# A change to a kernel

A Trainium2 kernel in Tile for eight cores. Each change is traced through the code before it is run; then its result is given, and at the end why.

## The inputs

From the reference program:

~~~python
D_MODEL = 1024
BATCH = 1
SEQ = 512
DEPTH = 2
HEAD_DIM = 64
GRID_W = 64
NEG_INF = -1e30
MLA_HEADS = 4
MLA_NOPE = 64
MLA_ROPE = 32
MLA_V = 64
Q_LORA = 256
KV_LORA = 128
ROPE_THETA = 10000.0
Q_BLOCK = 128
SWA_HEADS = 4
SWA_KV_HEADS = 2
SWA_HALF = 128
NA_HEADS = 4
NA_KH_MAX = 8
NA_KW = 16
DIL_CONFIGS = ((128, 1), (512, 4), (2048, 16))
DIL_GROUPS = 3
DIL_HEADS = 4
T5_BUCKETS = 32
T5_MAX_DIST = 1024
T5_HEADS = SWA_HEADS + DIL_GROUPS * DIL_HEADS
N_BRANCH = 4
BRANCH_W = 256
D_FF = 4 * D_MODEL
PLE_DIM = 256
SPLIT_WIDTHS = (Q_LORA, KV_LORA, MLA_ROPE,
                SWA_HEADS * HEAD_DIM, SWA_KV_HEADS * HEAD_DIM, SWA_KV_HEADS * HEAD_DIM,
                3 * NA_HEADS * HEAD_DIM, 3 * DIL_GROUPS * DIL_HEADS * HEAD_DIM,
                N_BRANCH * D_MODEL)
IN_COLS = sum(SPLIT_WIDTHS)
kernel_name = 'hybrid_gated_parallel_encoder'
_drawn_inputs = setup_float32
def setup_float32(seed: int = 0) -> dict:
    key = jax.random.key(0)
    ks = jax.random.split(key, 22)
    beta = (8 * DEPTH) ** -0.25
    def nrm(k, shape, scale):
        return jax.random.normal(k, shape, jnp.float32) * scale
    L = DEPTH
    return {
        'x': nrm(ks[0], (BATCH, SEQ, D_MODEL), 1.0),
        'p': nrm(ks[1], (DEPTH, BATCH, SEQ, PLE_DIM), 1.0),
        'ln_emb_g': 1.0 + nrm(ks[2], (D_MODEL,), 0.02),
        'ln_emb_b': nrm(ks[3], (D_MODEL,), 0.02),
        'rel_bias': nrm(ks[4], (T5_BUCKETS, T5_HEADS), 0.2),
        'w_in': nrm(ks[5], (L, D_MODEL, IN_COLS), D_MODEL ** -0.5),
        'mla_q_norm': 1.0 + nrm(ks[6], (L, Q_LORA), 0.02),
        'mla_w_uq': nrm(ks[7], (L, Q_LORA, MLA_HEADS * (MLA_NOPE + MLA_ROPE)), Q_LORA ** -0.5),
        'mla_kv_norm': 1.0 + nrm(ks[8], (L, KV_LORA), 0.02),
        'mla_w_ukv': nrm(ks[9], (L, KV_LORA, MLA_HEADS * (MLA_NOPE + MLA_V)), KV_LORA ** -0.5),
        'swa_sink': nrm(ks[10], (L, SWA_HEADS), 1.0),
        'na_rpb': nrm(ks[11], (L, NA_HEADS, 2 * NA_KH_MAX - 1, 2 * NA_KW - 1), 0.2),
        'w_branch': nrm(ks[12], (L, N_BRANCH, BRANCH_W, D_MODEL), BRANCH_W ** -0.5),
        'w_out': nrm(ks[13], (L, D_MODEL, D_MODEL), beta * D_MODEL ** -0.5),
        'ln1_g': 1.0 + nrm(ks[14], (L, D_MODEL), 0.02),
        'ln1_b': nrm(ks[15], (L, D_MODEL), 0.02),
        'w_ff1': nrm(ks[16], (L, D_MODEL, D_FF), beta * D_MODEL ** -0.5),
        'w_ff2': nrm(ks[17], (L, D_FF, D_MODEL), beta * D_FF ** -0.5),
        'w_ple': nrm(ks[18], (L, PLE_DIM, D_MODEL), beta * PLE_DIM ** -0.5),
        'w_ple_gate': nrm(ks[19], (L, D_MODEL, D_MODEL), D_MODEL ** -0.5),
        'ln2_g': 1.0 + nrm(ks[20], (L, D_MODEL), 0.02),
        'ln2_b': nrm(ks[21], (L, D_MODEL), 0.02),
    }
def setup_float32(seed=0):
    import zlib
    import numpy as np
    out = dict(_drawn_inputs(seed))
    spreads = {}
    factors = {'ln_emb_g': 2.865,
     'ln_emb_b': 2.749,
     'rel_bias': 8.0,
     'mla_q_norm': 8.0,
     'mla_kv_norm': 8.0,
     'swa_sink': 64.0,
     'na_rpb': 7.831}
    for name, (base, spread) in spreads.items():
        noise = np.random.default_rng([zlib.crc32(name.encode()), seed]).standard_normal(out[name].shape)
        drawn = base * np.exp(spread * noise) if base else spread * noise
        out[name] = jnp.asarray(drawn.astype(out[name].dtype))
    for name, factor in factors.items():
        out[name] = (out[name] * factor).astype(out[name].dtype)
    return out
def setup_inputs():
    return {k: jnp.asarray(v).astype(jnp.bfloat16) for k, v in setup_float32(0).items()}
~~~

## The kernel

This version passes the check below. Parts that the changes do not touch are left out, as marked.

~~~python
import numpy as np
from concourse import bass, mybir
BF = mybir.dt.bfloat16
F32 = mybir.dt.float32
F16 = mybir.dt.float16
ALU = mybir.AluOpType
ACT = mybir.ActivationFunctionType
AX = mybir.AxisListType
G8 = [list(range(8))]
C8 = ("core_a", "core_b", "hbm")
ALPHA = 4.0 ** 0.25
NEG = -1e30
def input_shard_spec():
    return {
        "x": (None, C8, None),
        "w_branch": (None, None, None, C8),
        "w_ff1": (None, None, C8),
        "w_ff2": (None, C8, None),
        "w_ple": (None, None, C8),
        "w_ple_gate": (None, None, C8),
    }
def _bf16(a):
    import ml_dtypes
    return np.ascontiguousarray(a).astype(ml_dtypes.bfloat16)
def _bucket(rel):
    n = np.abs(rel)
    big = 8 + (np.log(np.maximum(n, 1).astype(np.float32) / np.float32(8)) / np.float32(np.log(128.0)) * np.float32(8)).astype(np.int32)
    big = np.minimum(big, 15)
    return np.where(rel > 0, 16, 0) + np.where(n < 8, n, big)
def _tables():
    x = np.arange(1024)
    d = x - 511
    bk = _bucket(d)
    oh = np.zeros((2, 33, 3, 1024), np.float32)
    always = np.ones(1024, bool)
    ok = {
        (0, 0): None,
        (0, 1): np.abs(d) <= 128,
        (0, 2): None,
        (1, 0): (d % 4 == 0) & (np.abs(d) <= 256),
        (1, 1): np.abs(d) <= 64,
        (1, 2): (d % 16 == 0) & (np.abs(d) <= 1024),
    }
    for (p, s), m in ok.items():
        if m is None:
            oh[p, 32, s, :] = 0.0 if s == 0 else NEG
            continue
        oh[p, 32, s, ~m] = NEG
        for b in range(32):
            oh[p, b, s, m & (bk == b) & always] = 1.0
    c = np.arange(64)
    st = np.clip(c - 8, 0, 48)
    okc = (c[None, :] >= st[:, None]) & (c[None, :] < st[:, None] + 16)
    nm = np.where(okc, 0.0, NEG)
    na = np.zeros((2, 128, 512), np.float32)
    na[0] = np.tile(nm, (2, 8))
    fl = np.zeros((8, 128, 8), np.float32)
    for r in range(8):
        a = 1.0 - (r % 2)
        b = 1.0 - a
        fl[r, :, 0] = a
        fl[r, :, 1] = b
        fl[r, :, 2] = b * 0.125
        fl[r, :, 3] = a * (96.0 ** -0.5)
        fl[r, :, 4] = NEG * a
        fl[r, :, 5] = NEG * b
    inv = (np.float32(10000.0) ** (-np.arange(16, dtype=np.float32) / np.float32(16))).astype(np.float32)
    ang = np.arange(512, dtype=np.float32)[None, :] * inv[:, None]
    co, si = np.cos(ang), np.sin(ang)
    cs = np.concatenate([co, co, -si, si], 0)
    eye = np.eye(128)
    mk = np.zeros((128, 4, 128), np.float32)
    eu = np.zeros((128, 3, 128), np.float32)
    for part in range(2):
        for i in range(4):
            for u in range(3):
                mk[part * 12 + i * 3 + u, i, :] = -1.0
                eu[part * 12 + i * 3 + u, u, :] = 1.0
    cst = np.concatenate([eye, eye[::-1], mk.reshape(128, 512), eu.reshape(128, 384)], 1)
    return oh, na, fl, cs, cst
def kernel(tc, ins, outs):
    nc = tc.nc
    out = outs[0]
    oh_np, na_np, fl_np, cs_np, eye_np = _tables()
    oh_d = nc.inline_tensor(_bf16(oh_np.reshape(2, 33, 3072)), name="tbl_oh")
    na_d = nc.inline_tensor(_bf16(na_np), name="tbl_na")
    fl_d = nc.inline_tensor(fl_np, name="tbl_fl")
    cs_d = nc.inline_tensor(np.ascontiguousarray(cs_np.astype(np.float32)), name="tbl_cs")
    eye_d = nc.inline_tensor(_bf16(eye_np), name="tbl_eye")
    tq_d = nc.dram_tensor("toep", [8, 1024], BF)
    pid = nc.sync.partition_id()
    par = nc.sync.snap(pid % 2)
    hh = nc.sync.snap(pid // 2)
    h64 = nc.sync.snap(hh * 64)
    hp64 = nc.sync.snap((hh // 2) * 64)
    def B(v, lo, hi):
        return v.with_bounds(min_val=lo, max_val=hi)
    def sel(a, b):
        return nc.sync.snap(B(a + par * B(b - a, -8000, 8000), 0, 7900))
    offs = {}
# ... lines 101 to 110 left out
    with contextlib.ExitStack() as es:
        cp = es.enter_context(tc.sbuf_pool(name="const", bufs=1))
        wp = es.enter_context(tc.sbuf_pool(name="wts", bufs=1))
        ap = es.enter_context(tc.sbuf_pool(name="acts", bufs=1))
        tp = es.enter_context(tc.sbuf_pool(name="tmp", bufs=2))
        pp = es.enter_context(tc.psum_pool(name="ps", bufs=1))
        def psum(tag, shape=(128, 512), dt=F32):
            return pp.tile(list(shape), dt, tag=tag, name=tag, bufs={"m": 2, "s": 3, "o": 2, "g": 1}[tag])
        dma = nc.sync.dma_start
        adma = nc.scalar.dma_start
        V, S, T = nc.vector, nc.scalar, nc.tensor
        SYNC = mybir.DependencyInfo(mybir.DependencyClass.Sync, mybir.DependencyReason.DATA)
        def ldma(out, in_, after=None):
            d = nc.sync.dma_start(out=out, in_=in_)
            if after is not None:
                tc.add_manual_dep(d.ins, after.ins.name, SYNC, reason="hold the load back")
            return d
        def allgather(dst, src, pattern="R p f -> S p R f"):
            with tc.collective(replica_groups=G8, shared_outs=[dst], sems=1) as cc:
                (recv,) = cc.sems
                inc = cc.remote_dma_broadcast_einops(dst, src, remote_sem=recv, repeat=pattern)
                cc.wait_inc(recv, inc, acquire=[dst])
        def alltoall(dst, src, pattern="R p S f -> S p R f"):
            with tc.collective(replica_groups=G8, shared_outs=[dst], sems=1) as cc:
                (recv,) = cc.sems
                inc = cc.remote_dma_broadcast_einops(dst, src, remote_sem=recv, rearrange=pattern)
                cc.wait_inc(recv, inc, acquire=[dst])
        xt = ap.tile([64, 1024], BF, name="xt", tag="bigD")
        dma(xt[:], ins["x"][0, :, :])
        cst_b = cp.tile([128, 1152], BF, name="cst_b")
        adma(cst_b[:, 0:256], eye_d[:, 0:256])
        I, J = cst_b[:, 0:128], cst_b[:, 128:256]
        mmask = cst_b[:, 256:768]
        EU = [cst_b[:, 768 + 128 * u : 896 + 128 * u] for u in range(3)]
        lnrE = cp.tile([16, 128], BF, name="lnrE")
        for j, nm in enumerate(("ln_emb_g", "ln_emb_b")):
            adma(lnrE[8 * j : 8 * j + 8, :], ins[nm][:].rearrange("(a b) -> a b", b=128))
        scr = cp.tile([128, 8], F32, name="scr")
        nc.gpsimd.memset(scr[:], 1.0)
        def warm(func, after=None):
            S.activation(scr[0:1, 0:1], scr[0:1, 1:2] if after is None else after, func, scale=0.0)
        warm(ACT.Sqrt)
        fl = cp.tile([128, 8], F32, name="fl")
        adma(fl[:], fl_d[bass.ds(nc.scalar.partition_id(), 1), :, :].rearrange("o p f -> (o p) f"))
        fA, fB, fB8, fS, penA, penB = (fl[:, i : i + 1] for i in range(6))
        adma(cst_b[:, 256:1152], eye_d[:, 256:1152])
        lnr = cp.tile([64, 128], BF, name="lnr")
        for j, nm in enumerate(("ln1_g", "ln1_b", "ln2_g", "ln2_b")):
            adma(lnr[16 * j : 16 * j + 16, :], ins[nm][:, :].rearrange("l (a b) -> (l a) b", b=128))
        ones = cp.tile([128, 128], BF, name="ones")
        nc.gpsimd.memset(ones[:], 1.0)
        onem = cp.tile([128, 128], BF, name="onem")
        nc.gpsimd.memset(onem[:], 1.0 / 1024)
        W = []
        for l in range(2):
# ... lines 166 to 169 left out
            ):
                w[nm] = wp.tile(shp, BF, name=f"w{nm}{l}")
            W.append(w)
        def wcols(l, off, n):
            return ins["w_in"][l, :, bass.ds(off, n)].rearrange("(k p) c -> p k c", p=128)
        def load_x(l, after=None):
            w = W[l]
            w["x"] = wp.tile([128, 8, 448], BF, name=f"wx{l}", tag="wx")
            ldma(w["x"][:, :, 0:416], ins["w_in"][l, :, 0:416].rearrange("(k p) c -> p k c", p=128), after)
            nc.gpsimd.tensor_copy(w["x"][:, :, 416:432], w["x"][:, :, 400:416])
            nc.gpsimd.tensor_copy(w["x"][:, :, 432:448], w["x"][:, :, 384:400])
        def load_proj(l, after=None):
            w = W[l]
            for nm, n in (("qk0", 128), ("q", 128), ("k", 128), ("v", 192)):
                w[nm] = wp.tile([128, 8, n], BF, name=f"w{nm}{l}", tag=f"w{nm}")
            for nm, parts in (("q", ("q1", "q2")), ("k", ("k1", "k2")), ("qk0", ("q0", "k0")), ("v", ("v0", "v1", "v2"))):
                for j, o in enumerate(parts):
                    ldma(w[nm][:, :, j * 64 : j * 64 + 64], wcols(l, offs[o], 64), after)
        def load_mla(l, after=None):
            w = W[l]
            ldma(w["gq"][:], ins["mla_q_norm"][l, :].rearrange("(k p) -> p k", p=128), after)
            ldma(w["gkv"][:], ins["mla_kv_norm"][l, :].rearrange("(k p) -> p k", p=128), after)
            ldma(w["uq"][:, :, 0:96], ins["mla_w_uq"][l, :, bass.ds(hh * 96, 96)].rearrange("(k p) c -> p k c", p=128), after)
            nc.gpsimd.tensor_copy(w["uq"][:, :, 96:112], w["uq"][:, :, 80:96])
            nc.gpsimd.tensor_copy(w["uq"][:, :, 112:128], w["uq"][:, :, 64:80])
            ldma(w["ukv"][:], ins["mla_w_ukv"][l, :, bass.ds(hh * 128, 128)], after)
            nc.gpsimd.tensor_scalar(w["uq"][:], w["uq"][:], fA, None, op0=ALU.mult)
            nc.gpsimd.tensor_scalar(w["ukv"][:, 0:64], w["ukv"][:, 0:64], fA, None, op0=ALU.mult)
        def load_gates(l, after=None):
            W[l]["g"] = wp.tile([128, 8, 4, 128], BF, name=f"wg{l}", tag="wg")
            for n in range(4):
                ldma(W[l]["g"][:, :, n, :], wcols(l, pid * 128 + (4000 + 1024 * n), 128), after)
        def load_br(l, after=None):
            wb = ins["w_branch"]
            for n, (half, slot) in enumerate(((0, 0), (1, 0), (0, 1), (0, 2))):
                ldma(W[l]["br"][half * 64 : half * 64 + 64, slot, :, :], wb[l, n, :, :].rearrange("(h p) c -> p h c", p=64), after)
        def load_o(l, after=None):
            W[l]["o"] = wp.tile([128, 8, 1024], BF, name=f"wo{l}", tag="wo")
            for j in range(2):
                ldma(W[l]["o"][:, 4 * j : 4 * j + 4, :], ins["w_out"][l, 512 * j : 512 * j + 512, :].rearrange("(k p) c -> p k c", p=128), after)
        def load_ff(l, after1=None, after2=None):
            w = W[l]
            for nm, shp in (("f1", [128, 8, 512]), ("f2", [128, 4, 1024]), ("pg", [128, 8, 128])):
                w[nm] = wp.tile(shp, BF, name=f"w{nm}{l}", tag=f"w{nm}")
            ldma(w["f1"][:], ins["w_ff1"][l, :, :].rearrange("(k p) c -> p k c", p=128), after1)
            ldma(w["pg"][:], ins["w_ple_gate"][l, :, :].rearrange("(k p) c -> p k c", p=128), after1)
            ldma(w["f2"][:], ins["w_ff2"][l, :, :].rearrange("(k p) c -> p k c", p=128), after2 or after1)
        load_x(0)
        load_mla(0)
        cstb = ap.tile([128, 512], F32, name="cst_raw", tag="ah", bufs=2)
        csown = cp.tile([128, 64], F32, name="csown")
        dma(csown[64:128, :], cs_d[:, bass.ds(pid * 64, 64)])
        load_proj(0)
        oht = ap.tile([33, 3072], BF, name="oht", tag="bigB")
        dma(oht[:], oh_d[bass.ds(par, 1), :, :].rearrange("o p f -> (o p) f"))
        rb = cp.tile([33, 3], BF, name="rb")
        nc.gpsimd.memset(rb[:], 1.0)
        rbi = ins["rel_bias"]
        for u in range(3):
            off = nc.sync.snap(B(hh + par * (8, 4, 12)[u], 0, 15))
            with nc.allow_non_contiguous_dma(reason="one column of a small table"):
                dma(rb[0:32, u : u + 1], rbi[:, bass.ds(off, 1)])
        dma(cstb[64:128, :], cs_d[:, :])
        nam = ap.tile([128, 512], BF, name="nam", tag="nam")
        dma(nam[:], na_d[bass.ds(par, 1), :, :].rearrange("o p f -> (o p) f"))
        sk = cp.tile([128, 2], BF, name="sk")
# ... lines 236 to 238 left out
        sink = cp.tile([128, 2, 3], F32, name="sink")
        nc.gpsimd.memset(sink[:], NEG)
        def bc(t, n, m, inner):
            a = t.unsqueeze(2) if inner else t.unsqueeze(1)
            return a.to_broadcast([128, n, m])
        lncE = cp.tile([128, 16], F32, name="lncE")
        lnc = cp.tile([128, 64], F32, name="lnc")
        hall = ap.tile([128, 8, 512], F16, name="hall")
        hall4 = hall[:].rearrange("p k (r t) -> p k r t", t=64)
        def layernorm(z, g, b, name, split=True, send=True):
            zz = tp.tile([128, 512], BF, name="zz", bufs=1)
            for q in range(2):
                S.activation(zz[:, q * 256 : q * 256 + 256], z[:, q * 256 : q * 256 + 256], ACT.Square)
            st = psum("m")
            st2 = psum("m")
            for k in range(8):
                T.matmul(st[:, 0:64], lhsT=onem[:], rhs=z[:, k * 64 : k * 64 + 64], start=(k == 0), stop=(k == 7))
            for k in range(8):
                T.matmul(st2[:, 0:64], lhsT=onem[:], rhs=zz[:, k * 64 : k * 64 + 64], start=(k == 0), stop=(k == 7))
            mean = tp.tile([128, 64], F32, name="mean")
            V.tensor_copy(mean[:], st[:, 0:64])
            msq = tp.tile([128, 64], F32, name="msq")
            V.tensor_tensor(msq[:], mean[:], mean[:], op=ALU.mult)
            var = tp.tile([128, 64], F32, name="var")
            V.tensor_tensor(var[:], st2[:, 0:64], msq[:], op=ALU.subtract)
            V.tensor_scalar(var[:], var[:], 0.0, 1e-5, op0=ALU.max, op1=ALU.add)
            S.activation(var[:], var[:], ACT.Sqrt)
            z3 = z[:].rearrange("p (k t) -> p k t", t=64)
            zc = tp.tile([128, 8, 64], F32, name="zc", bufs=1)
            V.tensor_tensor(zc[:], z3, bc(mean[:], 8, 64, False), op=ALU.subtract)
            rs = tp.tile([128, 64], F32, name="rs")
            V.reciprocal(rs[:], var[:])
            V.tensor_tensor(zc[:], zc[:], bc(rs[:], 8, 64, False), op=ALU.mult)
            h = ap.tile([128, 8, 64], F16, name=name, tag="h", bufs=2)
            for k in range(4, 8):
                S.activation(h[:, k, :], zc[:, k, :], ACT.Identity, scale=g[:, k : k + 1], bias=b[:, k : k + 1])
            t_ = tp.tile([128, 4, 64], F32, name="lnt", bufs=1)
            V.tensor_tensor(t_[:], zc[:, 0:4], bc(g[:, 0:4], 4, 64, True), op=ALU.mult)
            V.tensor_tensor(h[:, 0:4], t_[:], bc(b[:, 0:4], 4, 64, True), op=ALU.add)
            hv = h[:].rearrange("p k t -> p (k t)")
            if send:
                allgather(hall4, h[:], "R p k t -> S p k R t")
            lo = None
            if split:
                lo = tp.tile([128, 8, 64], F16, name="hlo", bufs=1)
                V.tensor_tensor(t_[:], t_[:], bc(b[:, 0:4], 4, 64, True), op=ALU.add)
                V.tensor_tensor(lo[:, 0:4], t_[:], h[:, 0:4], op=ALU.subtract)
                zt = tp.tile([128, 4, 64], F32, name="lnu", bufs=1)
                for k in range(4, 8):
                    S.activation(zt[:, k - 4, :], zc[:, k, :], ACT.Identity, scale=g[:, k : k + 1], bias=b[:, k : k + 1])
                V.tensor_tensor(lo[:, 4:8], zt[:], h[:, 4:8], op=ALU.subtract)
            return hv, lo
        xps = psum("m", [128, 512], BF)
        for k in range(8):
            T.transpose(xps[:, k * 64 : k * 64 + 64], xt[:, k * 128 : k * 128 + 128], I[0:64, 0:64])
        zx = ap.tile([128, 512], BF, name="zx", tag="z")
        V.tensor_copy(zx[:], xps[:])
        lnp = psum("g", [128, 80], BF)
# ... lines 297 to 300 left out
        T.transpose(lnp[:, 16:80], lnr[:, :], I[0:64, 0:64])
        V.tensor_copy(lnc[:], lnp[:, 16:80])
        for l in range(2):
            V.tensor_scalar(sink[:, l, 1:2], sk[:, l : l + 1], fA, penB, op0=ALU.mult, op1=ALU.add)
        I16 = cp.tile([128, 128], F16, name="I16")
        nc.gpsimd.tensor_copy(I16[:], I)
        fBI = cp.tile([128, 128], F16, name="fBI")
        V.tensor_scalar(fBI[:], I, fB, None, op0=ALU.mult)
        selq = cp.tile([128, 128], BF, name="selq")
        nc.gpsimd.memset(selq[:], 0.0)
        V.tensor_scalar(selq[0:64, 0:64], I[0:64, 0:64], fB[0:64], None, op0=ALU.mult)
        selk = cp.tile([128, 128], BF, name="selk")
        nc.gpsimd.memset(selk[:], 0.0)
        V.tensor_scalar(selk[:, 0:64], I[:, 64:128], fB, None, op0=ALU.mult)
        rt = cp.tile([128, 512], F32, name="rt")
# ... lines 316 to 319 left out
        trow = ap.tile([1, 3, 1024], BF, name="trow", tag="bigC")
        for u in range(3):
            for c in range(2):
                tps = psum("o")
                T.matmul(tps[0:1, :], lhsT=rb[:, u : u + 1], rhs=oht[:, u * 1024 + c * 512 : u * 1024 + c * 512 + 512], start=True, stop=True)
                V.tensor_copy(trow[:, u, c * 512 : c * 512 + 512], tps[0:1, :])
        dma(tq_d[0:3, :], trow[0:1, :, :])
        dma(tq_d[3:4, :], trow[0:1, 2, :])
        with nc.allow_non_contiguous_dma(reason="small relative bias table"):
# ... lines 329 to 333 left out
        hank = ap.tile([128, 4, 896], BF, name="hank", tag="bigA")
        for u in range(4):
            dma(hank[:, u, :], bass.AP(tq_d, u * 1024, [[1, 128], [1, 896]]))
        bias = []
        for u in range(4):
            bt = cp.tile([128, 4, 512], BF, name=f"bias{u}")
            for i in range(4):
                bp = psum("o")
                T.matmul(bp[:], lhsT=J, rhs=hank[:, u, 384 - 128 * i : 896 - 128 * i], start=True, stop=(u < 2))
                if u >= 2:
                    T.matmul(bp[:], lhsT=I, rhs=nam[:], start=False, stop=True)
                if i % 2:
                    S.activation(bt[:, i, :], bp[:], ACT.Copy)
                else:
                    V.tensor_copy(bt[:, i, :], bp[:])
            bias.append(bt)
        load_gates(0)
        q0h = ap.tile([128, 512], F16, name="q0h")
        q0l = ap.tile([128, 512], F16, name="q0l")
        k0h = ap.tile([128, 512], F16, name="k0h")
        k0l = ap.tile([128, 512], F16, name="k0l")
        q1p = ap.tile([128, 512], F16, name="q1p")
        q2p = ap.tile([128, 512], F16, name="q2p")
        vt = ap.tile([128, 4, 3, 65], F16, name="vt")
        xn = ap.tile([128, 4, 64], F32, name="xn")
        yn = ap.tile([128, 13, 64], F16, name="yn")
        mxb = ap.tile([128, 128], BF, name="mxb")
# ... lines 361 to 363 left out
        zer = cp.tile([128, 128], BF, name="zer")
        nc.gpsimd.memset(zer[:], 0.0)
        ms = ap.tile([128, 2, 64], F32, name="ms")
        yt1 = ap.tile([128, 512], F16, name="yt1")
        yt2 = ap.tile([64, 512], F16, name="yt2")
        kk = ap.tile([128, 512], F16, name="kk")
        mrecv = ap.tile([128, 8, 64], F16, name="mrecv")
        precv = ap.tile([128, 8, 64], F16, name="precv")
        pw = []
        def ple_tables(after):
            pt = ap.tile([128, 2, 4, 256], BF, name="pt", tag="bigD")
            ldma(pt[:], ins["p"][:, 0, :, :].rearrange("l (i q) c -> q l i c", q=128), after)
            for l in range(2):
                ldma(W[l]["ple"][:], ins["w_ple"][l, :, :].rearrange("(k p) c -> p k c", p=128), after)
            pT = ap.tile([128, 2, 2, 512], BF, name="pT", tag="bigB")
            for l in range(2):
                for k in range(2):
                    ptp = psum("g", [128, 512], BF)
                    for i in range(4):
                        T.transpose(ptp[:, i * 128 : i * 128 + 128], pt[:, l, i, k * 128 : k * 128 + 128], I)
                    V.tensor_copy(pT[:, l, k, :], ptp[:])
                pwp = psum("g")
                for k in range(2):
                    T.matmul(pwp[:], lhsT=W[l]["ple"][:, k, :], rhs=pT[:, l, k, :], start=(k == 0), stop=(k == 1))
                pwt = cp.tile([128, 512], F16, name=f"pw{l}")
                S.activation(pwt[:], pwp[:], ACT.Copy, scale=0.5)
                pw.append(pwt)
        for l in range(2):
            w = W[l]
            def hk(k):
                return hall[:, k, :]
            def htok(k, i):
                return hall[:, k, i * 128 : i * 128 + 128]
            ah = ap.tile([128, 512], F32, name=f"ah{l}", tag="ah", bufs=2)
            nc.gpsimd.tensor_scalar(ah[:], h, ALPHA, None, op0=ALU.mult)
            with tc.high_priority():
# ... lines 400 to 406 left out
                csq = tp.tile([128, 192], BF, name="csq")
# ... lines 408 to 411 left out
                rka = tp.tile([128, 64], F32, name="rka")
                rkb = tp.tile([128, 64], F32, name="rkb")
# ... lines 414 to 425 left out
                xg = tp.tile([128, 2, 4, 64], F16, name="xg", bufs=1)
                S.activation(xg[:, 0], xn[:], ACT.Copy)
                V.tensor_tensor(xg[:, 1], xn[:], xg[:, 0], op=ALU.subtract)
                xall = ap.tile([128, 8, 512], F16, name="xall", tag="bigA")
                allgather(xall[:].rearrange("p a (r t) -> p a r t", t=64), xg[:].rearrange("p e a t -> p (e a) t"), "R p a t -> S p a R t")
            qps = psum("m")
# ... lines 432 to 435 left out
            kps = psum("m")
# ... lines 437 to 439 left out
            xps = psum("m")
            for k in range(8):
                T.matmul(xps[:], lhsT=w["qk0"][:, k, :], rhs=hk(k), start=(k == 0), stop=(k == 7))
            xo = tp.tile([128, 512], F16, name="xo", bufs=1)
            S.activation(xo[:], xps[:], ACT.Copy)
            with tc.high_priority():
# ... lines 446 to 453 left out
                qf = tp.tile([128, 512], F32, name="qf", bufs=1)
# ... lines 455 to 461 left out
            if l == 0:
                load_o(0, first)
                load_br(0, first)
                load_ff(0, first)
                load_mla(1, first)
                load_br(1, first)
            bs = [bias[0], bias[1], bias[2 + l]]
            qk = [[(q0h, k0h), (q0l, k0h), (q0h, k0l)], [(q1p, kk)], [(q2p, kk)]]
            mx = tp.tile([128, 4, 3], F32, name="mx", bufs=1)
            def span(u, i):
                return (max(0, i - 1) * 128, min(4, i + 2) * 128) if u == 1 else (0, 512)
            def rowmax(u):
                qt, kt_ = qk[u][0]
                for i in range(4):
                    a, b = span(u, i)
                    s_ = psum("s")
                    T.matmul(s_[:, a:b], lhsT=qt[:, i * 128 : i * 128 + 128], rhs=kt_[:, a:b], start=True, stop=True)
                    js = tp.tile([128, 512], BF, name="js")
                    V.tensor_tensor_reduce(js[:, a:b], s_[:, a:b], bs[u][:, i, a:b], 1.0, sink[:, l, u : u + 1], ALU.add, ALU.max, mx[:, i, u : u + 1])
            rowmax(0)
            rowmax(1)
            rowmax(2)
            mb = tp.tile([128, 4], F32, name="mb")
            V.reduce_max(mb[:], mx[:], axis=AX.X)
            mt = tp.tile([128, 4, 3], F32, name="mt")
# ... lines 487 to 492 left out
            mrow = tp.tile([128, 512], BF, name="mrow", bufs=1)
            V.tensor_tensor(mrow[:], mps[:], mmask, op=ALU.mult)
            es_ = tp.tile([128, 4, 3], F32, name="es")
            V.tensor_tensor(es_[:], sink[:, l, :].unsqueeze(1).to_broadcast([128, 4, 3]), mt[:], op=ALU.subtract)
            S.activation(es_[:], es_[:], ACT.Exp)
            vown = tp.tile([128, 4, 64], F16, name="vown", bufs=1)
            for i2 in range(2):
                vps = psum("m")
                for e in range(2):
                    for k in range(8):
                        T.matmul(vps[:, e * 192 : e * 192 + 192], lhsT=htok(k, 2 * i2 + e), rhs=w["v"][:, k, :], start=(k == 0), stop=(k == 7))
                vv = vps[:, 0:384].rearrange("p (e u c) -> p e u c", e=2, u=3)
                S.activation(vown[:, 2 * i2 : 2 * i2 + 2, :], vv[:, :, 0, :], ACT.Copy, scale=fB)
                V.tensor_copy(vt[:, 2 * i2 : 2 * i2 + 2, 1:3, 0:64], vv[:, :, 1:3, :])
            vup = psum("m")
            for i in range(4):
                T.matmul(vup[:, i * 64 : i * 64 + 64], lhsT=xall[:, 2, i * 128 : i * 128 + 128], rhs=w["ukv"][:, 64:128], start=True, stop=True)
            V.scalar_tensor_tensor(vt[:, :, 0, 0:64], vup[:, 0:256].rearrange("p (i c) -> p i c", i=4), fA, vown[:], op0=ALU.mult, op1=ALU.add)
            PTa = ap.tile([128, 3, 4, 512], F16, name="PTa", tag="bigD")
# ... lines 512 to 531 left out
            den = tp.tile([128, 4, 3], F32, name="den")
            for g_ in range(2):
                V.tensor_tensor(den[:, 2 * g_ : 2 * g_ + 2, :], opv[g_][:, :, :, 64], es_[:, 2 * g_ : 2 * g_ + 2, :], op=ALU.add)
            ds = tp.tile([128, 4], F32, name="ds")
            V.reduce_sum(ds[:], den[:], axis=AX.X)
            V.tensor_scalar(ds[:], ds[:], fB, None, op0=ALU.mult)
            f3 = tp.tile([128, 4, 3], F32, name="f3")
# ... lines 539 to 543 left out
            ynf = yn[:].rearrange("p a c -> p (a c)")
# ... lines 545 to 548 left out
            y2all = ap.tile([64, 8, 512], F16, name="y2all", tag="bigC")
# ... lines 550 to 555 left out
            V.tensor_copy(yt1[:], y1p[:])
            y1all = ap.tile([128, 8, 512], F16, name="y1all", tag="bigB")
            allgather(y1all[:], yt1[:])
            if l == 0:
                load_x(1, first)
                load_proj(1, first)
            tg = []
            for n in range(4):
                gp = psum("g")
                for k in range(8):
                    T.matmul(gp[:], lhsT=w["g"][:, k, n, :], rhs=hk(k), start=(k == 0), stop=(k == 7))
                t = ap.tile([128, 512], F16, name=f"tg{n}")
                S.activation(t[:], gp[:], ACT.Tanh, scale=0.5)
                tg.append(t)
            where = {0: (y1all, 0, 0, 0), 1: (y1all, 1, 0, 0), 2: (y2all, 0, 1, 0), 3: (y1all, 0, 2, 1)}
            acc = None
            for n in (2, 1, 0, 3):
# ... lines 573 to 577 left out
                gb = tp.tile([128, 512], F16, name="gb")
# ... lines 579 to 581 left out
                else:
                    na_ = tp.tile([128, 512], F16, name="acc", bufs=3)
# ... lines 584 to 587 left out
            zp = psum("m")
# ... lines 589 to 591 left out
            z = ap.tile([128, 512], F16, name="z1", tag="z")
            V.scalar_tensor_tensor(z[:], zp[:], 0.5, ah[:], op0=ALU.mult, op1=ALU.add)
            h1, _ = layernorm(z, lnc[:, 8 * l : 8 * l + 8], lnc[:, 16 + 8 * l : 24 + 8 * l], f"h1_{l}", split=False)
            ah1 = ap.tile([128, 512], F32, name=f"ah1{l}", tag="ah", bufs=2)
            nc.gpsimd.tensor_scalar(ah1[:], h1, ALPHA, None, op0=ALU.mult)
            f = ap.tile([128, 4, 512], BF, name="ff")
            for c in range(4):
# ... lines 599 to 603 left out
                rl = tp.tile([128, 512], BF, name="rl")
                S.activation(rl[:], fp[:], ACT.Relu)
                V.tensor_tensor(f[:, c, :], rl[:], rl[:], op=ALU.mult)
            if l == 0:
                ple_tables(first)
                load_gates(1, ff_first)
                load_o(1, ff_first)
# ... lines 611 to 613 left out
            pgt = tp.tile([128, 512], F16, name="pgt", bufs=1)
            S.activation(pgt[:], pgp[:], ACT.Tanh, scale=0.5)
            warm(ACT.Sqrt, pgt[0:1, 0:1])
            ple = tp.tile([128, 8, 64], F16, name="ple", bufs=1)
            V.scalar_tensor_tensor(ple[:].rearrange("p s t -> p (s t)"), pgt[:], 1.0, pw[l][:], op0=ALU.add, op1=ALU.mult)
            alltoall(precv[:], ple[:])
            res = ap.tile([128, 512], F32, name=f"res{l}", tag="res")
            nc.gpsimd.tensor_tensor(res[:], ah1[:], precv[:].rearrange("p k t -> p (k t)"), op=ALU.add)
            z2 = ap.tile([128, 512], F16, name="z2", tag="z")
            for hf in range(2):
                fo = ap.tile([128, 8, 4, 64], F16, name=f"fo{hf}", tag=("bigA", "bigD")[hf])
# ... lines 625 to 633 left out
                frecv = ap.tile([128, 8, 256], F16, name=f"frecv{hf}", tag=("bigB", "bigC")[hf])
# ... lines 635 to 640 left out
            if l == 0:
                load_ff(1, zsm)
# ... lines 643 to 645 left out
        ot = ap.tile([64, 1024], BF, name="ot")
        V.tensor_copy(ot[:], otp[:])
        oall = ap.tile([64, 8, 1024], BF, name="oall", tag="bigD")
# ... lines 649 to 651 left out
~~~

## The check

Each version is built for the chip and then run in the instruction-level simulator with its race detector on. The run must end, and the outputs must be finite and agree with the reference within bounds. A version can fail by a data race, a semaphore race, a deadlock, NaN or inf, wrong values, a read of memory that it has not written, or a refusal by the build. The simulator fills memory that was never written with NaN and refuses most reads of bytes that still belong to an earlier tile. Tile gives a tile its slot at its first write; tiles of one tag take their slots in the order in which the code first writes them, while other ready work may be reordered; a deadlock over slots is found when the kernel is built.

## Change 1, to the kernel above

~~~diff
--- before.py
+++ after.py
@@ -31,8 +31,7 @@
     x = np.arange(1024)
     d = x - 511
     bk = _bucket(d)
-    oh = np.zeros((2, 33, 3, 1024), np.float32)
-    always = np.ones(1024, bool)
+    oh = np.zeros((2, 99, 1024), np.float32)
     ok = {
         (0, 0): None,
         (0, 1): np.abs(d) <= 128,
@@ -43,11 +42,11 @@
     }
     for (p, s), m in ok.items():
         if m is None:
-            oh[p, 32, s, :] = 0.0 if s == 0 else NEG
+            oh[p, 96 + s, :] = 0.0 if s == 0 else NEG
             continue
-        oh[p, 32, s, ~m] = NEG
+        oh[p, 96 + s, ~m] = NEG
         for b in range(32):
-            oh[p, b, s, m & (bk == b) & always] = 1.0
+            oh[p, 32 * s + b, m & (bk == b)] = 1.0
     c = np.arange(64)
     st = np.clip(c - 8, 0, 48)
     okc = (c[None, :] >= st[:, None]) & (c[None, :] < st[:, None] + 16)
@@ -82,10 +81,13 @@
     nc = tc.nc
     out = outs[0]
     oh_np, na_np, fl_np, cs_np, eye_np = _tables()
-    oh_d = nc.inline_tensor(_bf16(oh_np.reshape(2, 33, 3072)), name="tbl_oh")
+    oh_d = nc.inline_tensor(_bf16(oh_np), name="tbl_oh")
     na_d = nc.inline_tensor(_bf16(na_np), name="tbl_na")
     fl_d = nc.inline_tensor(fl_np, name="tbl_fl")
     cs_d = nc.inline_tensor(np.ascontiguousarray(cs_np.astype(np.float32)), name="tbl_cs")
+    rb_np = np.zeros((99, 3), np.float32)
+    rb_np[96:99] = np.eye(3)
+    rb_d = nc.inline_tensor(_bf16(rb_np), name="tbl_rb")
     eye_d = nc.inline_tensor(_bf16(eye_np), name="tbl_eye")
     tq_d = nc.dram_tensor("toep", [8, 1024], BF)
     pid = nc.sync.partition_id()
@@ -118,6 +120,7 @@
             return pp.tile(list(shape), dt, tag=tag, name=tag, bufs={"m": 2, "s": 3, "o": 2, "g": 1}[tag])
         dma = nc.sync.dma_start
         adma = nc.scalar.dma_start
+        es.enter_context(tc.manual_schedule(engines={mybir.EngineType.PE}))
         V, S, T = nc.vector, nc.scalar, nc.tensor
         SYNC = mybir.DependencyInfo(mybir.DependencyClass.Sync, mybir.DependencyReason.DATA)
         def ldma(out, in_, after=None):
@@ -215,20 +218,20 @@
             ldma(w["pg"][:], ins["w_ple_gate"][l, :, :].rearrange("(k p) c -> p k c", p=128), after1)
             ldma(w["f2"][:], ins["w_ff2"][l, :, :].rearrange("(k p) c -> p k c", p=128), after2 or after1)
         load_x(0)
+        oht = ap.tile([99, 1024], BF, name="oht", tag="bigB")
+        dma(oht[:], oh_d[bass.ds(par, 1), :, :].rearrange("o p f -> (o p) f"))
+        rb = cp.tile([99, 3], BF, name="rb")
+        dma(rb[:], rb_d[:, :])
+        rbi = ins["rel_bias"]
+        for u in range(3):
+            off = nc.sync.snap(B(hh + par * (8, 4, 12)[u], 0, 15))
+            with nc.allow_non_contiguous_dma(reason="one column of a small table"):
+                dma(rb[32 * u : 32 * u + 32, u : u + 1], rbi[:, bass.ds(off, 1)])
         load_mla(0)
         cstb = ap.tile([128, 512], F32, name="cst_raw", tag="ah", bufs=2)
         csown = cp.tile([128, 64], F32, name="csown")
         dma(csown[64:128, :], cs_d[:, bass.ds(pid * 64, 64)])
         load_proj(0)
-        oht = ap.tile([33, 3072], BF, name="oht", tag="bigB")
-        dma(oht[:], oh_d[bass.ds(par, 1), :, :].rearrange("o p f -> (o p) f"))
-        rb = cp.tile([33, 3], BF, name="rb")
-        nc.gpsimd.memset(rb[:], 1.0)
-        rbi = ins["rel_bias"]
-        for u in range(3):
-            off = nc.sync.snap(B(hh + par * (8, 4, 12)[u], 0, 15))
-            with nc.allow_non_contiguous_dma(reason="one column of a small table"):
-                dma(rb[0:32, u : u + 1], rbi[:, bass.ds(off, 1)])
         dma(cstb[64:128, :], cs_d[:, :])
         nam = ap.tile([128, 512], BF, name="nam", tag="nam")
         dma(nam[:], na_d[bass.ds(par, 1), :, :].rearrange("o p f -> (o p) f"))
@@ -238,6 +241,7 @@
                 dma(sk[:, l : l + 1], ins["swa_sink"][l, bass.ds(hh, 1)].unsqueeze(0).to_broadcast([128, 1]))
         sink = cp.tile([128, 2, 3], F32, name="sink")
         nc.gpsimd.memset(sink[:], NEG)
+        load_gates(0)
         def bc(t, n, m, inner):
             a = t.unsqueeze(2) if inner else t.unsqueeze(1)
             return a.to_broadcast([128, n, m])
@@ -245,6 +249,10 @@
         lnc = cp.tile([128, 64], F32, name="lnc")
         hall = ap.tile([128, 8, 512], F16, name="hall")
         hall4 = hall[:].rearrange("p k (r t) -> p k r t", t=64)
+        def spin(n, rhs=None):
+            d = psum("g")
+            for _ in range(n):
+                T.matmul(d[:], lhsT=J, rhs=mmask if rhs is None else rhs, start=True, stop=True)
         def layernorm(z, g, b, name, split=True, send=True):
             zz = tp.tile([128, 512], BF, name="zz", bufs=1)
             for q in range(2):
@@ -255,6 +263,7 @@
                 T.matmul(st[:, 0:64], lhsT=onem[:], rhs=z[:, k * 64 : k * 64 + 64], start=(k == 0), stop=(k == 7))
             for k in range(8):
                 T.matmul(st2[:, 0:64], lhsT=onem[:], rhs=zz[:, k * 64 : k * 64 + 64], start=(k == 0), stop=(k == 7))
+            spin(8)
             mean = tp.tile([128, 64], F32, name="mean")
             V.tensor_copy(mean[:], st[:, 0:64])
             msq = tp.tile([128, 64], F32, name="msq")
@@ -278,6 +287,8 @@
             hv = h[:].rearrange("p k t -> p (k t)")
             if send:
                 allgather(hall4, h[:], "R p k t -> S p k R t")
+            if not split:
+                spin(10, hv)
             lo = None
             if split:
                 lo = tp.tile([128, 8, 64], F16, name="hlo", bufs=1)
@@ -317,37 +328,35 @@
         V.tensor_scalar(rt[0:64, :], rt[0:64, :], fB8[0:64], None, op0=ALU.mult)
         V.tensor_scalar(rt[0:64, :], rt[0:64, :], fS[0:64], None, op0=ALU.add)
         V.tensor_scalar(rt[64:128, :], cstb[64:128, :], fS[64:128], None, op0=ALU.mult)
-        trow = ap.tile([1, 3, 1024], BF, name="trow", tag="bigC")
-        for u in range(3):
-            for c in range(2):
-                tps = psum("o")
-                T.matmul(tps[0:1, :], lhsT=rb[:, u : u + 1], rhs=oht[:, u * 1024 + c * 512 : u * 1024 + c * 512 + 512], start=True, stop=True)
-                V.tensor_copy(trow[:, u, c * 512 : c * 512 + 512], tps[0:1, :])
-        dma(tq_d[0:3, :], trow[0:1, :, :])
-        dma(tq_d[3:4, :], trow[0:1, 2, :])
+        trow = ap.tile([3, 1024], BF, name="trow", tag="bigC")
+        for c in range(2):
+            tps = psum("o")
+            T.matmul(tps[0:3, :], lhsT=rb[:], rhs=oht[:, c * 512 : c * 512 + 512], start=True, stop=True)
+            V.tensor_copy(trow[:, c * 512 : c * 512 + 512], tps[0:3, :])
+        dma(tq_d[0:3, :], trow[:, :])
+        dma(tq_d[3:4, :], trow[2:3, :])
         with nc.allow_non_contiguous_dma(reason="small relative bias table"):
             for l in range(2):
                 dst = tq_d[bass.ds(par * 2 + (2 + l), 1), :].rearrange("o x -> (o x)")
                 dst = dst[48 : 48 + 960].rearrange("(a b) -> a b", b=64)[:, 0:31]
                 src = ins["na_rpb"][l, bass.ds(hh, 1), :, :].rearrange("o a b -> (o a) b")
                 dma(dst, src)
-        hank = ap.tile([128, 4, 896], BF, name="hank", tag="bigA")
-        for u in range(4):
-            dma(hank[:, u, :], bass.AP(tq_d, u * 1024, [[1, 128], [1, 896]]))
         bias = []
-        for u in range(4):
-            bt = cp.tile([128, 4, 512], BF, name=f"bias{u}")
-            for i in range(4):
-                bp = psum("o")
-                T.matmul(bp[:], lhsT=J, rhs=hank[:, u, 384 - 128 * i : 896 - 128 * i], start=True, stop=(u < 2))
-                if u >= 2:
-                    T.matmul(bp[:], lhsT=I, rhs=nam[:], start=False, stop=True)
-                if i % 2:
-                    S.activation(bt[:, i, :], bp[:], ACT.Copy)
-                else:
-                    V.tensor_copy(bt[:, i, :], bp[:])
-            bias.append(bt)
-        load_gates(0)
+        def bias_tables():
+            hank = ap.tile([128, 4, 896], BF, name="hank", tag="bigD")
+            dma(hank[:], bass.AP(tq_d, 0, [[1, 128], [1024, 4], [1, 896]]))
+            for u in (0, 1, 2, 3):
+                bt = cp.tile([128, 4, 512], BF, name=f"bias{u}")
+                for i in range(4):
+                    bp = psum("o")
+                    T.matmul(bp[:], lhsT=J, rhs=hank[:, u, 384 - 128 * i : 896 - 128 * i], start=True, stop=(u < 2))
+                    if u >= 2:
+                        T.matmul(bp[:], lhsT=I, rhs=nam[:], start=False, stop=True)
+                    if i % 2:
+                        S.activation(bt[:, i, :], bp[:], ACT.Copy)
+                    else:
+                        V.tensor_copy(bt[:, i, :], bp[:])
+                bias.append(bt)
         q0h = ap.tile([128, 512], F16, name="q0h")
         q0l = ap.tile([128, 512], F16, name="q0l")
         k0h = ap.tile([128, 512], F16, name="k0h")
@@ -428,16 +437,40 @@
                 V.tensor_tensor(xg[:, 1], xn[:], xg[:, 0], op=ALU.subtract)
                 xall = ap.tile([128, 8, 512], F16, name="xall", tag="bigA")
                 allgather(xall[:].rearrange("p a (r t) -> p a r t", t=64), xg[:].rearrange("p e a t -> p (e a) t"), "R p a t -> S p a R t")
-            qps = psum("m")
+            tg = []
+            def gate(n):
+                gp = psum("g")
+                for k in range(8):
+                    T.matmul(gp[:], lhsT=w["g"][:, k, n, :], rhs=hk(k), start=(k == 0), stop=(k == 7))
+                t = ap.tile([128, 512], F16, name=f"tg{n}")
+                S.activation(t[:], gp[:], ACT.Tanh, scale=0.5)
+                tg.append(t)
+            bs = [bias[0], bias[1], bias[2 + l]] if l else []
+            qk = [[(q0h, k0h), (q0l, k0h), (q0h, k0l)], [(q1p, kk)], [(q2p, kk)]]
+            mx = tp.tile([128, 4, 3], F32, name="mx", bufs=1)
+            def span(u, i):
+                return (max(0, i - 1) * 128, min(4, i + 2) * 128) if u == 1 else (0, 512)
+            def rowmax(u):
+                qt, kt_ = qk[u][0]
+                for i in range(4):
+                    a, b = span(u, i)
+                    s_ = psum("s")
+                    T.matmul(s_[:, a:b], lhsT=qt[:, i * 128 : i * 128 + 128], rhs=kt_[:, a:b], start=True, stop=True)
+                    js = tp.tile([128, 512], BF, name="js")
+                    V.tensor_tensor_reduce(js[:, a:b], s_[:, a:b], bs[u][:, i, a:b], 1.0, sink[:, l, u : u + 1], ALU.add, ALU.max, mx[:, i, u : u + 1])
+            qps = psum("s")
             for k in range(8):
                 T.matmul(qps[:], lhsT=w["q"][:, k, :], rhs=hk(k), start=(k == 0), stop=(k == 7))
             S.activation(q1p[0:64, :], qps[0:64, :], ACT.Copy, scale=0.125)
             V.tensor_scalar(q2p[64:128, :], qps[64:128, :], 0.125, None, op0=ALU.mult)
-            kps = psum("m")
+            kps = psum("s")
             for k in range(8):
                 T.matmul(kps[:], lhsT=w["k"][:, k, :], rhs=hk(k), start=(k == 0), stop=(k == 7))
             S.activation(kk[:], kps[:], ACT.Copy)
-            xps = psum("m")
+            if l == 1:
+                rowmax(1)
+                rowmax(2)
+            xps = psum("s")
             for k in range(8):
                 T.matmul(xps[:], lhsT=w["qk0"][:, k, :], rhs=hk(k), start=(k == 0), stop=(k == 7))
             xo = tp.tile([128, 512], F16, name="xo", bufs=1)
@@ -460,27 +493,33 @@
                 nc.gpsimd.tensor_copy(k0h[64:128, :], xall[64:128, 3, :])
                 nc.gpsimd.tensor_copy(k0l[64:128, :], xall[64:128, 7, :])
             if l == 0:
+                load_br(0, first)
                 load_o(0, first)
-                load_br(0, first)
                 load_ff(0, first)
-                load_mla(1, first)
-                load_br(1, first)
-            bs = [bias[0], bias[1], bias[2 + l]]
-            qk = [[(q0h, k0h), (q0l, k0h), (q0h, k0l)], [(q1p, kk)], [(q2p, kk)]]
-            mx = tp.tile([128, 4, 3], F32, name="mx", bufs=1)
-            def span(u, i):
-                return (max(0, i - 1) * 128, min(4, i + 2) * 128) if u == 1 else (0, 512)
-            def rowmax(u):
-                qt, kt_ = qk[u][0]
-                for i in range(4):
-                    a, b = span(u, i)
-                    s_ = psum("s")
-                    T.matmul(s_[:, a:b], lhsT=qt[:, i * 128 : i * 128 + 128], rhs=kt_[:, a:b], start=True, stop=True)
-                    js = tp.tile([128, 512], BF, name="js")
-                    V.tensor_tensor_reduce(js[:, a:b], s_[:, a:b], bs[u][:, i, a:b], 1.0, sink[:, l, u : u + 1], ALU.add, ALU.max, mx[:, i, u : u + 1])
+            else:
+                load_o(1, first)
+                load_ff(1, first)
+            vown = tp.tile([128, 4, 64], F16, name="vown", bufs=1)
+            for i2 in range(2):
+                vps = psum("m")
+                for e in range(2):
+                    for k in range(8):
+                        T.matmul(vps[:, e * 192 : e * 192 + 192], lhsT=htok(k, 2 * i2 + e), rhs=w["v"][:, k, :], start=(k == 0), stop=(k == 7))
+                vv = vps[:, 0:384].rearrange("p (e u c) -> p e u c", e=2, u=3)
+                S.activation(vown[:, 2 * i2 : 2 * i2 + 2, :], vv[:, :, 0, :], ACT.Copy, scale=fB)
+                V.tensor_copy(vt[:, 2 * i2 : 2 * i2 + 2, 1:3, 0:64], vv[:, :, 1:3, :])
+            vup = psum("m")
+            for i in range(4):
+                T.matmul(vup[:, i * 64 : i * 64 + 64], lhsT=xall[:, 2, i * 128 : i * 128 + 128], rhs=w["ukv"][:, 64:128], start=True, stop=True)
+            V.scalar_tensor_tensor(vt[:, :, 0, 0:64], vup[:, 0:256].rearrange("p (i c) -> p i c", i=4), fA, vown[:], op0=ALU.mult, op1=ALU.add)
+            if l == 0:
+                bias_tables()
+                bs[:] = [bias[0], bias[1], bias[2]]
+                rowmax(1)
+                rowmax(2)
             rowmax(0)
-            rowmax(1)
-            rowmax(2)
+            gate(0)
+            gate(1)
             mb = tp.tile([128, 4], F32, name="mb")
             V.reduce_max(mb[:], mx[:], axis=AX.X)
             mt = tp.tile([128, 4, 3], F32, name="mt")
@@ -495,19 +534,6 @@
             es_ = tp.tile([128, 4, 3], F32, name="es")
             V.tensor_tensor(es_[:], sink[:, l, :].unsqueeze(1).to_broadcast([128, 4, 3]), mt[:], op=ALU.subtract)
             S.activation(es_[:], es_[:], ACT.Exp)
-            vown = tp.tile([128, 4, 64], F16, name="vown", bufs=1)
-            for i2 in range(2):
-                vps = psum("m")
-                for e in range(2):
-                    for k in range(8):
-                        T.matmul(vps[:, e * 192 : e * 192 + 192], lhsT=htok(k, 2 * i2 + e), rhs=w["v"][:, k, :], start=(k == 0), stop=(k == 7))
-                vv = vps[:, 0:384].rearrange("p (e u c) -> p e u c", e=2, u=3)
-                S.activation(vown[:, 2 * i2 : 2 * i2 + 2, :], vv[:, :, 0, :], ACT.Copy, scale=fB)
-                V.tensor_copy(vt[:, 2 * i2 : 2 * i2 + 2, 1:3, 0:64], vv[:, :, 1:3, :])
-            vup = psum("m")
-            for i in range(4):
-                T.matmul(vup[:, i * 64 : i * 64 + 64], lhsT=xall[:, 2, i * 128 : i * 128 + 128], rhs=w["ukv"][:, 64:128], start=True, stop=True)
-            V.scalar_tensor_tensor(vt[:, :, 0, 0:64], vup[:, 0:256].rearrange("p (i c) -> p i c", i=4), fA, vown[:], op0=ALU.mult, op1=ALU.add)
             PTa = ap.tile([128, 3, 4, 512], F16, name="PTa", tag="bigD")
             ops = [psum("o"), psum("o")]
             for o in ops:
@@ -541,6 +567,7 @@
             ynv = yn[:, 0:12, :].rearrange("p (i u) c -> p i u c", u=3)
             for g_ in range(2):
                 V.tensor_tensor(ynv[:, 2 * g_ : 2 * g_ + 2], opv[g_][:, :, :, 0:64], f3[:, 2 * g_ : 2 * g_ + 2, :].unsqueeze(3).to_broadcast([128, 2, 3, 64]), op=ALU.mult)
+            gate(2)
             ynf = yn[:].rearrange("p a c -> p (a c)")
             y2p = psum("s")
             for i in range(4):
@@ -553,20 +580,13 @@
                 T.matmul(y1p[:, i * 128 : i * 128 + 128], lhsT=ynf[:, i * 192 : i * 192 + 128], rhs=I16[:], start=True, stop=False)
                 T.matmul(y1p[:, i * 128 : i * 128 + 128], lhsT=ynf[:, i * 192 + 64 : i * 192 + 192], rhs=fBI[:], start=False, stop=False)
                 T.matmul(y1p[:, i * 128 : i * 128 + 128], lhsT=ynf[:, i * 192 + 128 : i * 192 + 256], rhs=fBI[:], start=False, stop=True)
+            gate(3)
             V.tensor_copy(yt1[:], y1p[:])
             y1all = ap.tile([128, 8, 512], F16, name="y1all", tag="bigB")
             allgather(y1all[:], yt1[:])
             if l == 0:
-                load_x(1, first)
-                load_proj(1, first)
-            tg = []
-            for n in range(4):
-                gp = psum("g")
-                for k in range(8):
-                    T.matmul(gp[:], lhsT=w["g"][:, k, n, :], rhs=hk(k), start=(k == 0), stop=(k == 7))
-                t = ap.tile([128, 512], F16, name=f"tg{n}")
-                S.activation(t[:], gp[:], ACT.Tanh, scale=0.5)
-                tg.append(t)
+                ple_tables(first)
+            spin(14)
             where = {0: (y1all, 0, 0, 0), 1: (y1all, 1, 0, 0), 2: (y2all, 0, 1, 0), 3: (y1all, 0, 2, 1)}
             acc = None
             for n in (2, 1, 0, 3):
@@ -585,6 +605,7 @@
                     acc = na_
             warm(ACT.Sqrt, acc[0:1, 0:1])
             alltoall(mrecv[:], acc[:].rearrange("p (s t) -> p s t", t=64))
+            spin(8, acc[:])
             zp = psum("m")
             for kt in range(8):
                 for r in range(8):
@@ -605,9 +626,11 @@
                 S.activation(rl[:], fp[:], ACT.Relu)
                 V.tensor_tensor(f[:, c, :], rl[:], rl[:], op=ALU.mult)
             if l == 0:
-                ple_tables(first)
+                load_x(1, ff_first)
+                load_proj(1, ff_first)
+                load_mla(1, ff_first)
+                load_br(1, ff_first)
                 load_gates(1, ff_first)
-                load_o(1, ff_first)
             pgp = psum("g")
             for k in range(8):
                 T.matmul(pgp[:], lhsT=w["pg"][:, k, :], rhs=hk(k), start=(k == 0), stop=(k == 7))
@@ -638,8 +661,6 @@
                     zsm = T.matmul(zs[:, 0:256], lhsT=I16[:], rhs=frecv[:, r, :], start=(r == 0), stop=(r == 7))
                 V.tensor_tensor(z2[:, hf * 256 : hf * 256 + 256], zs[:, 0:256], res[:, hf * 256 : hf * 256 + 256], op=ALU.add)
             h, hlo = layernorm(z2, lnc[:, 32 + 8 * l : 40 + 8 * l], lnc[:, 48 + 8 * l : 56 + 8 * l], f"h2_{l}", split=(l == 0), send=(l == 0))
-            if l == 0:
-                load_ff(1, zsm)
         otp = psum("m", [64, 1024], F16)
         for k in range(8):
             T.transpose(otp[:, k * 128 : k * 128 + 128], h[:, k * 64 : k * 64 + 64], I16[:])
~~~

### Trace

1. The diff in order.
 - `_tables`: `oh` becomes [2, 99, 1024]; bias rows at `32*s+b`, mask rows at `96+s`; `always` goes.
 - `kernel`: `oh_d` unreshaped; new `rb_d` [99,3] with an identity in rows 96 to 98.
 - `tc.manual_schedule(engines={PE})` is entered.
 - `oht` (tag `bigB`) and `rb` become [99, ...] and load earlier; `load_gates(0)` moves up.
 - `spin` writes a `psum("g")` tile; it is called in `layernorm`, before the branch loop and after `alltoall(mrecv...)`.
 - `trow` becomes [3,1024] (`bigC`), from two matmuls.
 - `hank` moves to `bigD`, filled by one DMA, inside `bias_tables()`, called in layer 0.
 - `gate(n)` replaces the gate loop; `qps`, `kps`, `xps` take tag `s`; `rowmax` and the `vown` block move.
 - Loads move: `load_o(1)`, `load_ff(1)` into layer 1; `load_x/proj/mla/br(1)` behind `ff_first`.
 - `ple_tables(first)` moves from after the FF loop to directly after `allgather(y1all[:], yt1[:])`; then `spin(14)`.

2. One-hot product. Does the single matmul give the same rows? For u = 0, column 0 of `rb` holds bias values in rows 0 to 31, 1.0 in row 96 and zero elsewhere. So row 0 of `tps` is bias through `oh[p, b]` plus `oh[p, 96]`. For u = 2, rows 64 to 95 and row 98 contribute. The row count is 96 + 3 = 99, which agrees with both tiles. The zeros of `rb` come from `dma(rb[:], rb_d[:, :])`, and the three column DMAs overwrite part of the same tile, a write-after-write that Tile tracks. Contraction 99 is within 128, and output partitions 0 to 2 start at 0. Closed.

3. `hank`. Does the one DMA stay inside `toep`? The largest index is 127 + 3·1024 + 895 = 4094, below 8192. Rows 0 to 2 come from `trow`, row 3 from `trow[2:3]`, and the small `na_rpb` DMAs overwrite pieces of rows 2 and 3 or of 4 and 5 earlier in the code. Every byte read has a writer. Destination [128,4,896] matches [128],[4],[896].

4. `bigD` chain. The order is `xt`, `hank`, `PTa`, `pt`, `fo1`. The readers of `xt` are the transposes into `xps` before the first layer norm; the readers of `hank` are the `bp` matmuls, which precede the writes of `PTa`. `bigA` loses `hank`, so `xall` gets its slot sooner. These links are forward.

5. `bs` and `rowmax`. In layer 0 `bs` starts as `[]`; is it read empty? `rowmax` runs only after `bs[:] = [bias[0], bias[1], bias[2]]`. In layer 1 it is `[bias[0], bias[1], bias[3]]` at creation, and `rowmax(1)`, `rowmax(2)` follow the writes of `q1p`, `q2p`, `kk`. `mx` receives all three columns before `reduce_max`. Closed.

6. `spin`. Operands: `J` is bf16 [128,128]; the moving operand is `mmask`, `hv` or `acc`, each 512 columns, so the output is one 2 KiB bank. Tag `g` has one slot; each `d` has matmul writers only and is released after the last. Nothing reads `d`, so its values cannot reach the output. `mmask` in the first layer norm comes from the `adma` of columns 256 to 1151.

7. PSUM in the moved projections. `s` has three slots. `qps` and `kps` are evacuated by ScalarE and VectorE copies, and the eight `s_` tiles of layer 1 rotate behind their `tensor_tensor_reduce`. Each reader depends only on earlier PE work, so PE order is satisfiable there. `gate(n)` takes `g`, released by its Tanh; `tg` is appended in order 0, 1, 2, 3.

8. Weight tags. `load_o(1, first)` and `load_ff(1, first)` now sit in layer 1, after all layer-0 readers of `wo`, `wf1`, `wpg`, `wf2`. `load_x(1, ff_first)` follows the readers of `wx0`. The definitions of `first` and `ff_first` are in left-out lines, though both names were used before. No backward link appears.

9. The moved `ple_tables(first)`. It holds
 `pT = ap.tile([128, 2, 2, 512], BF, name="pT", tag="bigB")`, and pool `ap` has `bufs=1`. Just before the call stands `y1all = ap.tile([128, 8, 512], F16, name="y1all", tag="bigB")` and its `allgather`. So one slot serves both, first-written in code order: `oht`, `y1all`, `pT`. Who must finish before `pT` gets the slot? Every reader of `y1all`. Those are reached through `where = {0: (y1all, ...), ...}` in the loop `for n in (2, 1, 0, 3)`, which stands after the call. Branches 0, 1 and 3 use it; the exact lines are left out, but no printed read precedes the loop.

10. Run of the call, trip l = 0, k = 0. Four `T.transpose` write `ptp` (tag `g`, one slot). Then `V.tensor_copy(pT[:, 0, 0, :], ptp[:])` is the first write of `pT`; it waits for the release of `y1all`. Trip k = 1: the transposes need slot `g`, held by the first `ptp` until that copy has run. Even with a free bank, `T.matmul(pwp[:], ..., rhs=pT[:, l, k, :])` needs the copy.

11. Could PE run the branch matmuls first and free `y1all`? Without the new line they would be other ready work and might move ahead. With `tc.manual_schedule(engines={mybir.EngineType.PE})` PE is, by its name, kept in code order; the code order is second transposes, `pwp`, `spin(14)`, then the branch loop. The branch products against `W[l]["br"]` can only be matmuls on TensorE. The Trainium skill's TensorE page states that MATMULs start and complete in program order, with only LDWEIGHTS pulled ahead, so hardware does not break the order either.

12. Does another path break the cycle? `pT` could take the slot before `y1all` only against the first-write order of the tag. In the earlier version `ple_tables` stood after the FF loop, behind every `y1all` read, so `pT` then found a finished tile. `pt` in `bigD` follows `PTa`, whose readers precede `y1p`; that half is sound. The cycle is: branch matmul after `pwp` on PE; `pwp` after the `pT` copy; the copy after release of `y1all`; release after the branch matmul.

13. Weighing. The table rewrite, `hank`, `spin`, the PSUM retagging and the weight moves close. The `bigB` cycle does not depend on timing and occurs in layer 0 on every core. It concerns slots, so it should surface while the kernel is being built, before any value is computed. The forecast is a deadlock; the remaining doubt is how strictly the manual schedule holds PE to code order.

Verdict before the run: it deadlocks (chance of passing: 7 in 100).

### Result

The version deadlocked.

~~~text
concourse.bass_interp.DeadlockException: Deadlock detected!
Tile g_235 (needed by I-236, InstMatmult from kernel.py::255) is waiting for a slot of tag 'g' (without tag= or offset=, a tile's tag is its name) of pool 'ps' (bufs=1); all of that tag's slots are held by g_211.
If the tiles on a line above must be live at the same time, raise bufs= for their tag or give some of them another tag.
Core 0, ins I-237, InstMatmult from kernel.py::255 deadlocked waiting for instruction I-236, InstMatmult from kernel.py::255 to start in instruction I-237
Core 0, ins I-238, InstMatmult from kernel.py::255 deadlocked waiting for instruction I-237, InstMatmult from kernel.py::255 to start in instruction I-238
Core 0, ins I-279, InstMatmult from kernel.py::312 deadlocked waiting for instruction I-243, InstMatmult from kernel.py::255 to start in instruction I-279
Core 0, ins I-280, InstTensorCopy from kernel.py::313 deadlocked waiting for instruction I-279, InstMatmult from kernel.py::312 to complete in instruction I-280
Core 0, ins I-300, InstMatmult from kernel.py::334 deadlocked waiting for instruction I-279, InstMatmult from kernels/tile
~~~

## Why change 1 failed

Another version passed the same check. Against the failing version:

~~~diff
--- before.py
+++ after.py
@@ -304,13 +304,14 @@
             T.transpose(xps[:, k * 64 : k * 64 + 64], xt[:, k * 128 : k * 128 + 128], I[0:64, 0:64])
         zx = ap.tile([128, 512], BF, name="zx", tag="z")
         V.tensor_copy(zx[:], xps[:])
-        lnp = psum("g", [128, 80], BF)
+        lnp = psum("s", [128, 16], BF)
         T.transpose(lnp[:, 0:16], lnrE[:, :], I[0:16, 0:16])
         V.tensor_copy(lncE[:], lnp[:, 0:16])
         with tc.high_priority():
             h, hlo = layernorm(zx, lncE[:, 0:8], lncE[:, 8:16], "hE")
-        T.transpose(lnp[:, 16:80], lnr[:, :], I[0:64, 0:64])
-        V.tensor_copy(lnc[:], lnp[:, 16:80])
+        lnp2 = psum("s", [128, 64], BF)
+        T.transpose(lnp2[:], lnr[:, :], I[0:64, 0:64])
+        V.tensor_copy(lnc[:], lnp2[:])
         for l in range(2):
             V.tensor_scalar(sink[:, l, 1:2], sk[:, l : l + 1], fA, penB, op0=ALU.mult, op1=ALU.add)
         I16 = cp.tile([128, 128], F16, name="I16")
@@ -380,7 +381,7 @@
         precv = ap.tile([128, 8, 64], F16, name="precv")
         pw = []
         def ple_tables(after):
-            pt = ap.tile([128, 2, 4, 256], BF, name="pt", tag="bigD")
+            pt = ap.tile([128, 2, 4, 256], BF, name="pt", tag="bigC")
             ldma(pt[:], ins["p"][:, 0, :, :].rearrange("l (i q) c -> q l i c", q=128), after)
             for l in range(2):
                 ldma(W[l]["ple"][:], ins["w_ple"][l, :, :].rearrange("(k p) c -> p k c", p=128), after)
@@ -513,6 +514,7 @@
                 T.matmul(vup[:, i * 64 : i * 64 + 64], lhsT=xall[:, 2, i * 128 : i * 128 + 128], rhs=w["ukv"][:, 64:128], start=True, stop=True)
             V.scalar_tensor_tensor(vt[:, :, 0, 0:64], vup[:, 0:256].rearrange("p (i c) -> p i c", i=4), fA, vown[:], op0=ALU.mult, op1=ALU.add)
             if l == 0:
+                ple_tables(None)
                 bias_tables()
                 bs[:] = [bias[0], bias[1], bias[2]]
                 rowmax(1)
@@ -584,8 +586,6 @@
             V.tensor_copy(yt1[:], y1p[:])
             y1all = ap.tile([128, 8, 512], F16, name="y1all", tag="bigB")
             allgather(y1all[:], yt1[:])
-            if l == 0:
-                ple_tables(first)
             spin(14)
             where = {0: (y1all, 0, 0, 0), 1: (y1all, 1, 0, 0), 2: (y2all, 0, 1, 0), 3: (y1all, 0, 2, 1)}
             acc = None
~~~

The message reports tag `g`, which has one slot: a tile first written by `T.matmul(d[:], lhsT=J, ...)` waits for it while `g_211` holds it. That holder is `lnp = psum("g", [128, 80], BF)`, the only tile of tag `g` that the code makes before the first layer norm. The message does not print its Python name, but by the hunk headers `kernel.py::255` is the matmul of `spin`, and the stuck `kernel.py::312` and `kernel.py::313` are the late transpose into `lnp` and the copy out of it.

`lnp` is first written by `T.transpose(lnp[:, 0:16], ...)`. Its last use is `V.tensor_copy(lnc[:], lnp[:, 16:80])`, fed by `T.transpose(lnp[:, 16:80], ...)`, and both stand after `layernorm(zx, ...)`. Inside that call the new `spin(8)` asks for `g`. So `spin` needs the release of `lnp`, the release needs the second transpose, and the added `manual_schedule` on PE puts that transpose behind `spin`. The I-237 and I-238 lines show that in-order chain inside `spin`; the I-279 line shows the late transpose behind I-243, the last of the eight matmuls of `spin(8)`, and the I-280 line shows the copy behind that transpose.

The rule, from the message: a tile waits until a slot of its tag is freed.

The repair's hunk 1 cures this: `lnp` shrinks and moves to `s`, and a separate `lnp2` holds the late transpose. Moving `ple_tables` before `y1all` is written also removes the second, later cycle over `bigB` that the trace inferred.

On a chip. The build stops while the instructions are being ordered, so no program exists and nothing reaches a chip.

The trace in hindsight. The forecast was right, but by another cause: steps 9 to 12 decided it on `bigB` in layer 0, while the message names `g`, and its line numbers place the fault in the first layer norm.

Step 6 passed over the fault: it noted "Tag `g` has one slot" yet never listed `lnp`, live across that `spin`. Step 7 holds for the `s` and `gate` tiles that it names, but it did not look at `lnp` either. Step 13 is false in "`spin`" among what "close".

The `bigB` cycle was not reached by the run; the passing version lacks it, since `ple_tables(None)` now precedes `y1all`. Steps 8, 9 and 11 rested on left-out lines. The doubt about PE order is settled by the I-279 line, where a transpose into another tile waits for the last matmul of `spin` to start.

To carry over. When a change adds a tile to a one-slot tag and pins an engine to code order, list every tile of that tag live at each new call and check whether its last use stands after the call.
